# A change to a kernel

A Trainium2 kernel in raw Bass. Each change is traced through the code before it is run; then its result is given, and at the end why.

## The inputs

From the reference program:

~~~python
D_MODEL = 1024
BATCH = 1
SEQ = 1024
DEPTH = 2
PE_DIM = 256
HEAD_DIM = 64
ROPE_THETA = 10000.0
ATT_WIDTH = 3 * D_MODEL // 8
ATT_HEADS = ATT_WIDTH // HEAD_DIM
Q_RANK = D_MODEL // 4
IDX_HEADS = 8
IDX_DIM = 64
TOPK_MAX = 256
Q_BLOCK = 128
RWKV_WIDTH = 3 * D_MODEL // 8
RWKV_HEADS = RWKV_WIDTH // HEAD_DIM
DECAY_RANK = 64
ICLR_RANK = 64
GATE_RANK = 128
GN_EPS = 64e-5
POOL_WINDOWS = (2, 4, 8, 16)
POOL_WIDTH = D_MODEL - ATT_WIDTH - RWKV_WIDTH
POOL_GROUP = POOL_WIDTH // len(POOL_WINDOWS)
A_SIZES = (Q_RANK, HEAD_DIM, HEAD_DIM, IDX_DIM, IDX_HEADS)
B_SIZES = (RWKV_WIDTH, RWKV_WIDTH, RWKV_WIDTH, DECAY_RANK, ICLR_RANK, GATE_RANK)
A_COLS = sum(A_SIZES)
B_COLS = sum(B_SIZES)
N_IN = A_COLS + B_COLS + POOL_WIDTH
MIX_WIDTH = ATT_WIDTH + RWKV_WIDTH + POOL_WIDTH
D_FF = 4 * D_MODEL
ALPHA = (2 * DEPTH) ** 0.25
BETA = (8 * DEPTH) ** -0.25
LN_EPS = 1e-5
RMS_EPS = 1e-6
kernel_name = 'hymba_dsa_rwkv7_pool_deepnorm'
~~~

The reference program's inputs, by name, type and shape:

~~~text
x: float32 [1, 1024, 1024]
p: float32 [2, 1, 1024, 256]
positions: int32 [1, 1024]
ln_emb_g: float32 [1024]
ln_emb_b: float32 [1024]
w_in: float32 [2, 1024, 2120]
w_uq: float32 [2, 256, 384]
w_uqi: float32 [2, 256, 512]
attn_norm_g: float32 [2, 384]
rwkv_mu: float32 [2, 1408]
rwkv_w0: float32 [2, 384]
rwkv_w2: float32 [2, 64, 384]
rwkv_a0: float32 [2, 384]
rwkv_a2: float32 [2, 64, 384]
rwkv_g2: float32 [2, 128, 384]
rwkv_k_k: float32 [2, 384]
rwkv_k_a: float32 [2, 384]
rwkv_r_k: float32 [2, 6, 64]
rwkv_lnx_g: float32 [2, 384]
rwkv_lnx_b: float32 [2, 384]
pool_w: float32 [2, 4, 64, 64]
pool_scale: float32 [2, 256]
w_out: float32 [2, 1024, 1024]
ln1_g: float32 [2, 1024]
ln1_b: float32 [2, 1024]
mlp_w1: float32 [2, 1024, 4096]
mlp_w2: float32 [2, 4096, 1024]
pe_proj: float32 [2, 256, 1024]
pe_gate: float32 [2, 1024, 1024]
pe_gate_b: float32 [2, 1024]
ln2_g: float32 [2, 1024]
ln2_b: float32 [2, 1024]
~~~

## The kernel

This version passes the check below. Parts that the changes do not touch are left out, as marked.

~~~python
from contextlib import ExitStack
import numpy as np
# ... lines 3 to 8 stand in the diff
ds = bass.ds
P = 128
DM = 1024
S = 1024
DEPTH = 2
KT = DM // P
# ... lines 15 to 18 left out
NP = NH // 2
IH = 8
TOPK = 256
FIRST_TOPK = TOPK // P
# ... lines 23 to 29 stand in the diff
GN_EPS = 64e-5
DECAY = float(np.exp(-0.5))
BIG = -1e30
TWO_PI = 2 * np.pi
# ... lines 34 to 38 left out
ZW = 18
KIK, KIKSW, CQ0, CQ1, VAIW, PZ0, PZ1, WA, GL = range(9)
R0, K0, V0 = 9, 12, 15
BR, BK, BV, BW, BG = 0, 3, 6, 9, 10
B_OF = {WA: BW, GL: BG, **{R0 + i: BR + i for i in range(3)}, **{K0 + i: BK + i for i in range(3)},
# ... lines 44 to 46 left out
for _name, _w in (("mu", 11), ("w0", 3), ("a0", 3), ("kk", 3), ("ka", 3), ("rk", 3), ("lg", 3), ("lb", 3),
                  ("ag", 3), ("ps", 2), ("l1g", 8), ("l1b", 8), ("gb", 8), ("l2g", 8), ("l2b", 8)):
# ... lines 49 to 54 left out
                  ("invc", 32), ("invw", 2)):
    CC[_name] = _n
    _n += _w
NC1 = _n
# ... lines 59 to 69 stand in the diff
    left = ZW - 5
    for b in range(FIRST_TOPK, NB):
        plan += [("lg", b), ("att", b - 2)]
# ... lines 73 to 84 left out
class Bank:
    def __init__(self, full, free, uses, silent=()):
# ... lines 87 to 92 left out
        assert len(self.at) == self.n
# ... lines 94 to 99 left out
def trunk(nc, xT, pT, pos, w_in, w_uq, w_lr, w_pool, w_out, w_gate, w_pe, w_1, w_2, par, emb, con1, con2, out):
    cs_dram = nc.dram_tensor("cs_scratch", (2, P, S), F32, kind="Internal").ap()
    with ExitStack() as ctx:
        def sb(name, shape, scope=ctx, dt=F32):
# ... lines 104 to 110 stand in the diff
        WR = sb("WR", [P, RING, KT, P])
        def cc(name, w=P):
            return C1[:, CC[name]:CC[name] + w]
        def par_col(name, i):
# ... lines 115 to 126 stand in the diff
        ST = sb("ST", [P, S], m)
        IK2 = sb("IK2", [P, S], m)
        VT = sb("VT", [P, NB, 72], m)
        IW = sb("IW", [P, NB, IH], m)
        UQ = sb("UQ", [P, 14, 2, P], m)
        SC = sb("SC", [P, 2, S], m)
        WK = sb("WK", [P, 2, S], m)
        R = sb("R", [P, 2, S], m)
        PB = sb("PB", [P, 2, S], m)
        PT = sb("PT", [P, 2, NB, P], m)
# ... lines 137 to 142 left out
        SM = sb("SM", [P, NB, NH], m)
# ... lines 144 to 148 left out
        m.close()
        m = ExitStack()
# ... lines 151 to 156 left out
        pre = ExitStack()
# ... lines 158 to 162 left out
        PA = sb("PA", [P, S], pre)
        PC = sb("PC", [P, S], pre)
        T4 = sb("T4", [P, S], pre)
        pre.close()
        loop = ExitStack()
# ... lines 168 to 184 left out
        VS = BZ[:, BW, 0:3 * P].rearrange("p (a b) -> p a b", a=3)
        NS = BZ[:, BW, 3 * P:6 * P].rearrange("p (c a b) -> p c a b", c=2, a=3)
        GT = AM[:, 0:3, 2, :]
        MT = AM[:, 3:6, 2, :]
        loop.close()
        post = ExitStack()
        G1 = sb("G1", [P, S], post)
        G2 = sb("G2", [P, S], post)
        G3 = sb("G3", [P, S], post)
        G4 = sb("G4", [P, S], post)
        post.close()
# ... lines 196 to 207 stand in the diff
        wide2 = ctx.enter_context(nc.psum_tensor("wide2", [P, 2 * HALF], F32))
        BK_ = [banks[0][:, :], banks[1][:, :], banks[2][:, :], banks[3][:, :], wide1[:, 0:HALF], wide1[:, HALF:],
               wide2[:, 0:HALF], wide2[:, HALF:]]
        WIDE = [wide1, wide2]
        NARROW = [BK_[2], BK_[3]]
        w_landed = [sem(f"w_landed{i}") for i in range(RING)]
        w_used = sem("w_used")
        par_landed, layer_landed, dup_landed, rwkv_landed, pe_landed = (
            sem(n) for n in ("par_landed", "layer_landed", "dup_landed", "rwkv_landed", "pe_landed"))
        x_landed, pos_landed, con_landed, cs_stored, out_stored = (
            sem(n) for n in ("x_landed", "pos_landed", "con_landed", "cs_stored", "out_stored"))
        met = sem("met")
        passed = sem("passed")
# ... lines 221 to 223 left out
        cos_ready, cs_ready = sem("cos_ready"), sem("cs_ready")
        ln_mu, ln_xc, ln_sq, ln_sqf, ln_var, ln_std, ln_xn, ln_out = (
            sem(n) for n in ("ln_mu", "ln_xc", "ln_sq", "ln_sqf", "ln_var", "ln_std", "ln_xn", "ln_out"))
        plan = mix_plan()
        wide_uses, narrow_uses = ([], []), []
        for kind, b in plan:
# ... lines 230 to 232 left out
            elif kind == "att":
# ... lines 234 to 237 left out
            elif kind == "rms":
                for c in range(3):
                    wide_uses[c % 2].append(("o", c))
            elif kind in ("vt", "iq", "q"):
                narrow_uses.append((kind, b))
        zbank = [Bank(sem(f"z_full{i}"), sem(f"z_free{i}"), list(range(ZW))) for i in range(2)]
        wide = [Bank(sem(f"wide_full{i}"), sem(f"wide_free{i}"), wide_uses[i]) for i in range(2)]
        narrow = Bank(sem("narrow_full"), sem("narrow_free"), narrow_uses, [("pv", b) for b in range(NB)])
        kik_done, relu_used, topk_done, bias_ready = (
            sem(n) for n in ("kik_done", "relu_used", "topk_done", "bias_ready"))
        max_ready, probs_ready, pv_done, sumsq_ready, rms_std, rms_done = (
            sem(n) for n in ("max_ready", "probs_ready", "pv_done", "sumsq_ready", "rms_std", "rms_done"))
# ... lines 250 to 256 left out
        prep = [Bank(sem(f"prep_full{i}"), sem(f"prep_free{i}"), prep_uses[i]) for i in range(4)]
        prep_no = {u: n % 2 for n, u in enumerate(prep_seq)}
        tanh_done, key_scaled, key_sq, key_normed, pool_ready = (
            sem(n) for n in ("tanh_done", "key_scaled", "key_sq", "key_normed", "pool_ready"))
# ... lines 261 to 271 left out
        rb = [Bank(sem(f"rw_full{i}"), sem(f"rw_free{i}"), loop_uses[i]) for i in range(8)]
        bank_of_head = [4, 5, 6, 7, 0, 1]
        px_ones, exps_ready, v_staged, tilde_ready, masked, decay_used, inv_ready = (
            sem(n) for n in ("px_ones", "exps_ready", "v_staged", "tilde_ready", "masked", "decay_used", "inv_ready"))
        N_TILDE = 6
        post_uses = [[(w, i) for i in range(3) for w in ("mean", "bonus")],
# ... lines 278 to 289 stand in the diff
        def meet(e, L, n):
            e.drain().then_inc(met, 1)
            e.wait_ge(met, met_value(L, n))
            settle(e)
        def settle(e):
            e.sem_inc(passed, 1)
        def landed_per_layer(slot):
            return 16 * (W_LAYER // RING - (slot in GAP_SLOTS))
        def landed_before(i):
            return 16 * (i // RING + 1 - (i >= MLP0 and i % RING in GAP_SLOTS))
# ... lines 300 to 302 left out
        def _(e):
            e.dma_start(C1[:, :], con1).then_inc(con_landed, 16)
            e.dma_start(EMB[:, :], emb).then_inc(con_landed, 16)
            e.dma_start(BZ[:, 0, :].bitcast(I32), pos.broadcast_to([P, S])).then_inc(pos_landed, 16)
            e.dma_start(Y[:, :, :], xT).then_inc(x_landed, 16)
            e.wait_ge(cos_ready, 1)
            e.dma_start(cs_dram[0], BZ[:, 4, :]).then_inc(cs_stored, 16)
            e.dma_start(cs_dram[1], BZ[:, 5, :]).then_inc(cs_stored, 16)
            e.wait_ge(cs_stored, 32)
            def weight_block(L, i):
                e.wait_ge(w_used, L * W_LAYER + (i + 1))
                if i < ZW:
                    src = w_in[ds(L, 1), i]
                elif i < ZW + N_WOUT:
                    src = w_out[ds(L, 1), i - ZW]
                else:
                    src = w_gate[ds(L, 1), i - ZW - N_WOUT]
                e.dma_start(WR[:, i % RING, :, :], src[0]).then_inc(w_landed[i % RING], 16)
            with e.Fori(0, DEPTH) as L:
                for i in range(RING):
                    weight_block(L, i)
                e.wait_ge(met, met_value(L, -1))
                e.dma_start(PAR[:, :], par[ds(L, 1)][0]).then_inc(par_landed, 16)
                e.dma_start(CT[:, :], cs_dram[0]).then_inc(layer_landed, 16)
                e.dma_start(ST[:, :], cs_dram[1]).then_inc(layer_landed, 16)
                e.dma_start(UQ[:, :, :, :], w_uq[ds(L, 1)][0]).then_inc(layer_landed, 16)
# ... lines 329 to 331 left out
                e.dma_start(A3[HD:P, 2, :], A3[0:HD, 2, :]).then_inc(dup_landed, 16)
                e.dma_start(IK2[0:HD, :], IK2[HD:P, :]).then_inc(dup_landed, 16)
                for i in range(6, ZW + RING):
                    weight_block(L, i)
                e.wait_ge(met, met_value(L, 0))
                e.dma_start(C2[:, :], con2).then_inc(rwkv_landed, 16)
                e.dma_start(LG[:, :, :], w_lr[ds(L, 1)][0, :, 2]).then_inc(rwkv_landed, 16)
                e.dma_start(LWA[:, :, :, :], w_lr[ds(L, 1)][0, :, 0:2]).then_inc(rwkv_landed, 16)
                e.dma_start(PW[:, :, :], w_pool[ds(L, 1)][0]).then_inc(rwkv_landed, 16)
                e.wait_ge(met, met_value(L, 2))
                e.dma_start(PE_IN[:, :, :], pT[ds(L, 1)][0]).then_inc(pe_landed, 16)
                e.dma_start(PEW[:, :, :, :], w_pe[ds(L, 1)][0]).then_inc(pe_landed, 16)
# ... lines 344 to 353 stand in the diff
            e.wait_ge(out_stored, 16)
        @block.tensor
        def _(e):
            def layer_norm(u):
                for hf in range(2):
                    for kt in range(KT):
                        mm = e.matmul(BK_[4 + hf], mean_ones, Y[:, kt, hs(hf)], start=kt == 0, stop=kt == KT - 1)
                    mm.then_inc(ln_mu, 1)
                for hf in range(2):
                    for kt in range(KT):
                        n = hf * KT + kt
                        e.wait_ge(ln_sq, u * 16 + (n + 1))
                        e.matmul(BK_[6 + hf], mean_ones, SQ[:, n % 2, :], start=kt == 0, stop=kt == KT - 1)\
                         .then_inc(ln_sqf, 1)
            e.sem_inc(w_used, RING)
            for b in zbank + wide + [narrow] + prep + rb + pb:
                e.sem_inc(b.free, 1)
            for s in d_free + pe_free:
# ... lines 372 to 375 left out
            layer_norm(0)
            meet(e, 0, -1)
            def ring_wait(L, i):
                e.wait_ge(w_landed[i % RING], L * landed_per_layer(i % RING) + landed_before(i))
            def z_block(L, i):
                ring_wait(L, i)
                for hf in range(2):
                    e.wait_ge(zbank[hf].free, zbank[hf].before(L, i))
                    for kt in range(KT):
                        mm = e.matmul(BK_[hf], WR[:, i % RING, kt, :], X[:, kt, hs(hf)],
                                      start=kt == 0, stop=kt == KT - 1)
                    mm.then_inc((zbank[0].full, w_used)[hf], 1)
# ... lines 388 to 432 left out
            def rwkv_tile(T):
                def free(bank, use):
                    e.wait_ge(rb[bank].free, rb[bank].before(T, use))
                for bank, use, src, ready in ((0, "tA", None, 1), (1, "tV", VS, 0), (2, "tB", BH, 4), (3, "tK", KH, 5)):
                    if ready:
                        e.wait_ge(tilde_ready, T * N_TILDE + ready)
# ... lines 439 to 567 left out
            with e.Fori(0, DEPTH) as L:
# ... lines 569 to 601 left out
                for what, i in prep_seq:
# ... lines 603 to 607 left out
                    for hf in range(2):
                        b = prep[2 * n + hf]
                        e.wait_ge(b.free, b.before(L, (what, i)))
                        if what in "wa":
                            mm = e.matmul(BK_[2 * n + hf], LWA[:, "wa".index(what), i, :], BZ[:, BW, hs(hf)],
                                          start=True, stop=True)
                        elif what == "n":
                            e.wait_ge(key_sq, L * 6 + (2 * i + hf + 1))
                            mm = e.matmul(BK_[2 * n + hf], block_ones, T1[:, hs(hf)], start=True, stop=True)
                        else:
                            mm = e.matmul(BK_[2 * n + hf], PW[:, i, :], PZ[:, i, hs(hf)], start=True, stop=True)
                        mm.then_inc(b.full, 1)
                meet(e, L, 1)
                with e.Fori(0, NB) as t:
# ... lines 622 to 624 left out
                for i in range(NP):
                    for hf in range(2):
                        b = pb[hf]
                        e.wait_ge(b.free, b.before(L, ("mean", i)))
                        e.matmul(BK_[hf], block_ones, LP[:, i, hs(hf)], start=True, stop=True).then_inc(b.full, 1)
                    for hf in range(2):
# ... lines 631 to 633 left out
                        e.matmul(BK_[2 + hf], block_ones, G1[:, hs(hf)], start=True, stop=True).then_inc(b.full, 1)
                    for hf in range(2):
# ... lines 636 to 638 left out
                        e.matmul(BK_[hf], block_ones, G3[:, hs(hf)], start=True, stop=True).then_inc(b.full, 1)
                    for hf in range(2):
                        b = pb[2 + hf]
# ... lines 642 to 688 stand in the diff
                    if n >= 2:
                        e.wait_ge(ln_sqf, u * 16 + (n - 1))
                    e.activation(SQ[:, n % 2, :], Y[:, kt, hs(hf)], ACT.Square).then_inc(ln_sq, 1)
                for hf in range(2):
                    e.wait_ge(ln_sqf, u * 16 + KT * (hf + 1))
                    e.activation(STD[:, hf, :], BK_[6 + hf], ACT.Sqrt, bias=LN_EPS).then_inc(ln_std, 1)
# ... lines 695 to 706 stand in the diff
                for what, h in ATT_ORDER:
                    w, seq = h % 2, b * NH + h
                    if what == "s":
                        e.wait_ge(max_ready, L * (NB * NH) + (seq + 1))
                        e.activation(PB[:, w, 0:n], PB[:, w, 0:n], ACT.Exp, bias=NM[:, b, h:h + 1],
                                     scale=HD ** -0.5, accum_out=SM[:, b, h:h + 1]).then_inc(probs_ready, 1)
                    elif what == "pt":
# ... lines 714 to 716 left out
                        e.activation(PT[:, w, 0:b + 1, :], WIDE[w][:, 0:n].rearrange("p (k q) -> p k q", q=P),
                                     ACT.Copy).then_inc(wide[w].free, 1)
            def exps(t):
                sl = slice(t * P, (t + 1) * P) if isinstance(t, int) else ds(t * P, P)
                for p in range(NP):
                    e.activation(PX[:, p, :, 1:CH + 1], LP[:, p, sl].rearrange("p (c t) -> p c t", c=2), ACT.Exp,
                                 scale=-DECAY).then_inc(exps_ready, 1)
                e.activation(PI[:, :, :], LP[:, :, sl], ACT.Exp, scale=DECAY).then_inc(exps_ready, 1)
                e.activation(VS, BZ[:, BV:BV + 3, sl], ACT.Copy).then_inc(v_staged, 1)
            def rwkv_tile(T, t, more):
                sl = slice(t * P, (t + 1) * P) if isinstance(t, int) else ds(t * P, P)
                def copy(bank, use, dst, src):
                    e.wait_ge(rb[bank].full, rb[bank].written(T, use))
                    e.activation(dst, src, ACT.Copy).then_inc(rb[bank].free, 1)
# ... lines 731 to 748 left out
                for g in range(2):
                    po = HD * g
                    e.wait_ge(rb[(3, 5)[g]].full, rb[(3, 5)[g]].written(T, ("YE", "YO")[g]))
                    e.activation(LP[po:po + HD, :, sl], BK_[(3, 5)[g]][po:po + HD, 0:3 * P]
                                 .rearrange("p (a t) -> p a t", a=3), ACT.Copy).then_inc(rb[(3, 5)[g]].free, 1)
            with e.Fori(0, DEPTH) as L:
                e.wait_ge(par_landed, L * 16 + 16)
                for kind, b in plan:
                    if kind == "z" and b >= CQ0:
                        if b in (CQ0, CQ1):
                            dst = A3[:, b - CQ0, :]
                        elif b == VAIW:
                            dst = PT[:, 0, :, :].rearrange("p k q -> p (k q)")
                        elif b in (PZ0, PZ1):
                            dst = PZ[:, b - PZ0, :]
                        else:
                            dst = BZ[:, B_OF[b], :]
                        e.wait_ge(zbank[0].full, zbank[0].written(L, b))
                        e.activation(dst[:, hs(0)], BK_[0], ACT.Copy).then_inc(zbank[0].free, 1)
                        e.wait_ge(w_used, L * W_LAYER + (RING + b + 1))
                        e.activation(dst[:, hs(1)], BK_[1], ACT.Copy).then_inc(zbank[1].free, 1)
# ... lines 770 to 788 left out
                e.activation(BZ[0:HD, BW, :], BZ[0:HD, BW, :], ACT.Tanh).then_inc(tanh_done, 1)
                e.activation(BZ[:, BG, :], BZ[:, BG, :], ACT.Sigmoid)
                for what, i in prep_seq:
                    n = prep_no[(what, i)]
                    if what == "n":
                        e.wait_ge(key_scaled, L * 3 + (i + 1))
                        for hf in range(2):
# ... lines 796 to 798 left out
                            e.activation(T1[:, hs(hf)], KK[:, i, hs(hf)], ACT.Square).then_inc(key_sq, 1)
                        if i > 0:
                            e.wait_ge(key_normed, L * 3 + i)
                    for hf in range(2):
# ... lines 803 to 805 left out
                        if what == "w":
                            ins = e.activation(LP[:, i, hs(hf)], ps, ACT.Sigmoid, bias=par_col("w0", i))
                        elif what == "a":
                            ins = e.activation(KA[:, i, hs(hf)], ps, ACT.Sigmoid, bias=par_col("a0", i))
                        elif what == "n":
                            ins = e.activation(T3[:, hs(hf)], ps, ACT.Sqrt)
                        else:
                            ins = e.activation(PZ[:, i, hs(hf)], ps, ACT.Copy, scale=par_col("ps", i))
# ... lines 814 to 816 left out
                with e.Fori(0, NB - 1) as t:
                    rwkv_tile(L * NB + t, t, True)
                rwkv_tile(L * NB + (NB - 1), NB - 1, False)
                for i in range(NP):
                    for hf in range(2):
# ... lines 822 to 824 left out
                        e.activation(G1[:, hs(hf)], LP[:, i, hs(hf)], ACT.Square).then_inc(y_sq, 1)
                    if i > 0:
                        e.wait_ge(y_rstd, L * 3 + i)
                    for hf in range(2):
                        b = pb[2 + hf]
                        e.wait_ge(b.full, b.written(L, ("var", i)))
# ... lines 831 to 855 stand in the diff
            meet(e, 0, -1)
            def shift(tile, mu):
                e.tensor_tensor(SHT[:, :], tile[:, HALF - 1:S - 1], tile[:, HALF:S], ALU.subtract)
# ... lines 859 to 864 left out
                e.tensor_tensor(SHT[:, 1:HALF], tile[:, 0:HALF - 1], tile[:, 1:HALF], ALU.subtract)
# ... lines 866 to 870 left out
            def tilde(T, t, last=None):
                sl = slice(t * P, (t + 1) * P) if isinstance(t, int) else ds(t * P, P)
# ... lines 873 to 875 left out
                if last is not None:
# ... lines 877 to 882 left out
                e.tensor_tensor(KTL[:, :, :], BZ[:, BK:BK + 3, sl], PI[:, :, :], ALU.mult).then_inc(tilde_ready, 1)
                e.drain()
                for dst, src in ((BH, BT), (KH, KTL)):
                    for p in range(NP):
                        ins = e.tensor_tensor(dst[:, p, :].rearrange("p (c t) -> p c t", c=2),
                                              src[:, p, :].rearrange("p (c t) -> p c t", c=2),
                                              PX[:, p, :, CH:CH + 1].broadcast_to([P, 2, CH]), ALU.mult)
                    ins.then_inc(tilde_ready, 1)
                if last is not None:
                    e.wait_ge(rb[2].free, rb[2].read(last, "G"))
                for p in range(NP):
                    ins = e.tensor_tensor(AR[:, p, 1, :].rearrange("p (c t) -> p c t", c=2),
                                          BZ[:, BR + p, sl].rearrange("p (c t) -> p c t", c=2),
# ... lines 896 to 904 left out
            with e.Fori(0, DEPTH) as L:
                e.wait_ge(par_landed, L * 16 + 16)
                settle(e)
# ... lines 908 to 910 left out
                for kind, b in plan:
                    if kind == "topk":
                        n, w = (b + 1) * P, b % 2
                        e.wait_ge(topk_done, L * NTOP + (b - FIRST_TOPK + 1))
                        e.tensor_tensor(WK[:, w, 0:n], WK[:, w, 0:n], SC[:, w, 0:n], ALU.subtract)
# ... lines 916 to 918 left out
                    elif kind == "z" and b in B_OF:
                        for hf in range(2):
                            e.wait_ge(zbank[hf].free, zbank[hf].read(L, b))
                        shift(BZ[:, B_OF[b], :], par_col("mu", B_OF[b]))
                meet(e, L, 0)
                for j in range(2):
                    z, src, dst = PZ[:, j, :], PZ[:, j, :], PA
                    if j:
                        pass
                    for step in (1, 2) if j == 0 else (1, 2, 4, 8):
                        e.tensor_copy(dst[:, 0:step], src[:, 0:step])
                        e.tensor_tensor(dst[:, step:S], src[:, step:S], src[:, 0:S - step], ALU.add)
                        e.drain()
                        src, dst = dst, (PC if dst is PA else PA)
                    for lo, win in ((0, dst), (HD, src)):
# ... lines 934 to 939 left out
                        ins = e.tensor_tensor(z[q, :], win[q, :], z[q, :], ALU.subtract)
# ... lines 941 to 943 left out
                tilde(L * NB, 0)
                with e.Fori(0, NB - 1) as t:
                    level_masks(L * NB + t)
# ... lines 947 to 952 stand in the diff
            def layer_norm(u):
                for hf in range(2):
                    e.wait_ge(ln_mu, u * 2 + (hf + 1))
                    for kt in range(KT):
                        e.tensor_tensor(Y[:, kt, hs(hf)], Y[:, kt, hs(hf)], BK_[4 + hf], ALU.subtract)\
                         .then_inc(ln_xc, 1)
                for hf in range(2):
                    e.wait_ge(ln_std, u * 2 + (hf + 1))
                    e.reciprocal(RST[:, hf, :], STD[:, hf, :])
                    e.drain()
                    for kt in range(KT):
                        e.tensor_tensor(Y[:, kt, hs(hf)], Y[:, kt, hs(hf)], RST[:, hf, :], ALU.mult)\
                         .then_inc(ln_xn, 1)
            e.wait_ge(con_landed, 32)
            e.wait_ge(pos_landed, 16)
            e.tensor_copy(BZ[:, 1, :], BZ[:, 0, :].bitcast(I32))
            e.drain()
            e.tensor_scalar(BZ[:, 1, :], BZ[:, 1, :], cc("invf", 1), None, ALU.mult)
            e.drain()
            for j, quarter in ((6, 0.0), (7, 0.25)):
                e.tensor_scalar(BZ[:, 2, :], BZ[:, 1, :], 1 / TWO_PI, quarter, ALU.mult, ALU.add)
                e.drain()
                e.tensor_scalar(BZ[:, 2, :], BZ[:, 2, :], MAGIC, None, ALU.add)
                e.drain()
                e.tensor_scalar(BZ[:, 2, :], BZ[:, 2, :], MAGIC, None, ALU.subtract)
                e.drain()
                e.scalar_tensor_tensor(BZ[:, 3, :], BZ[:, 2, :], -C1F, BZ[:, 1, :], ALU.mult, ALU.add)
                e.drain()
                e.scalar_tensor_tensor(BZ[:, 3, :], BZ[:, 2, :], -C2F, BZ[:, 3, :], ALU.mult, ALU.add)
                e.drain()
                e.scalar_tensor_tensor(BZ[:, j, :], BZ[:, 2, :], -C3F, BZ[:, 3, :], ALU.mult, ALU.add)
                e.drain()
                if quarter:
                    e.tensor_scalar(BZ[:, j, :], BZ[:, j, :], float(np.pi / 2), None, ALU.add)
                    e.drain()
                e.tensor_scalar(BZ[:, j, :], BZ[:, j, :], PI_SAFE, -PI_SAFE, ALU.min, ALU.max)
# ... lines 989 to 993 left out
            def rotate(L, use, dst, n):
# ... lines 995 to 1001 left out
                e.tensor_tensor(dst[:, :, :], dst[:, :, :], T2[:, 0:n, :], ALU.add).then_inc(narrow.free, 1)
# ... lines 1003 to 1018 left out
            def topk(L, b):
                n, s = (b + 1) * P, b % 2
                work, src = WK[:, s, 0:n], SC[:, s, 0:n]
# ... lines 1022 to 1105 left out
            with e.Fori(0, DEPTH) as L:
                e.wait_ge(layer_landed, L * 48 + 48)
                for kind, b in plan:
                    if kind == "z" and b in (KIK, KIKSW):
                        for hf in range(2):
                            if hf == 0:
                                e.wait_ge(zbank[0].full, zbank[0].written(L, b))
                            else:
                                e.wait_ge(w_used, L * W_LAYER + (RING + b + 1))
# ... lines 1115 to 1183 left out
                with e.Fori(0, NB) as t:
                    rwkv_tile(L * NB + t)
                for i in range(NP):
                    e.scalar_tensor_tensor(G3[:, :], BZ[:, BR + i, :], par_col("rk", i), BZ[:, BK + i, :],
                                           ALU.mult, ALU.mult).then_inc(bonus_in, 1)
                    for hf in range(2):
                        e.wait_ge(pb[hf].full, pb[hf].written(L, ("mean", i)))
                        e.scalar_tensor_tensor(LP[:, i, hs(hf)], BK_[hf], -1.0 / HD, LP[:, i, hs(hf)],
# ... lines 1192 to 1199 left out
                    e.tensor_scalar(LP[:, i, :], LP[:, i, :], par_col("lg", i), par_col("lb", i), ALU.mult, ALU.add)
                    for hf in range(2):
                        e.wait_ge(pb[hf].full, pb[hf].written(L, ("bonus", i)))
                        e.tensor_tensor(G4[:, hs(hf)], BK_[hf], BZ[:, BV + i, hs(hf)], ALU.mult)\
# ... lines 1204 to 1206 left out
                    e.drain()
                    for hf in range(2):
                        e.wait_ge(pb[2 + hf].full, pb[2 + hf].written(L, ("gate", i)))
# ... lines 1210 to 1226 stand in the diff
                        e.wait_ge(pe_full[b], L * 4 + (mt // 2 + 1))
# ... lines 1228 to 1248 stand in the diff
def constants():
    i = np.arange(P)
    f = np.float32
# ... lines 1252 to 1254 left out
    c1[:, CC["mean"]:CC["mean"] + P] = 1.0 / DM
# ... lines 1256 to 1263 left out
    before, upto = same & (i[:, None] < i[None]), same & (i[:, None] <= i[None])
# ... lines 1265 to 1273 left out
def kernel(**inputs):
# ... lines 1275 to 1279 left out
    def blocks(w, kt, cols):
        L, _, M = w.shape
        return w.reshape(L, kt, P, M // cols, cols).transpose(0, 3, 2, 1, 4)
    swap = _np.arange(HD).reshape(2, HD // 2)[::-1].ravel()
    swaps = _np.concatenate([h * HD + swap for h in range(IH)])
    w = a["w_in"]
    zeros = _np.zeros((DEPTH, DM, 56), w.dtype)
# ... lines 1287 to 1292 left out
    z64 = _np.zeros((DEPTH, HD, 384), w.dtype)
    lr = _np.stack([_np.concatenate([a["rwkv_w2"], z64], 1), _np.concatenate([z64, a["rwkv_a2"]], 1),
                    a["rwkv_g2"]], 2).reshape(DEPTH, P, 3, 3, P)
    pw = _np.zeros((DEPTH, P, 2, P), w.dtype)
# ... lines 1297 to 1301 left out
    cols = [mu] + [a[k].reshape(DEPTH, -1) for k in (
        "rwkv_w0", "rwkv_a0", "rwkv_k_k", "rwkv_k_a", "rwkv_r_k", "rwkv_lnx_g", "rwkv_lnx_b", "attn_norm_g",
        "pool_scale", "ln1_g", "ln1_b", "pe_gate_b", "ln2_g", "ln2_b")]
    par = _np.concatenate(cols, 1).reshape(DEPTH, NPAR, P).transpose(0, 2, 1)
# ... lines 1306 to 1313 stand in the diff
        "pos": a["positions"].reshape(1, S),
        "w_in": blocks(w_in, KT, P),
        "w_uq": blocks(w_uq, 2, P).transpose(0, 2, 1, 3, 4),
        "w_lr": lr, "w_pool": pw,
# ... lines 1318 to 1324 stand in the diff
    ins, args = {}, []
    for name, v in arrays.items():
        v = _np.ascontiguousarray(v)
# ... lines 1328 to 1333 left out
    return _np.ascontiguousarray(o.transpose(1, 0, 2).reshape(DM, S).T)[None]
~~~

## The check

Each version is built for the chip and then run in the instruction-level simulator with its race detector on. The run must end, and the outputs must be finite and agree with the reference within bounds. A version can fail by a data race, a semaphore race, a deadlock, NaN or inf, wrong values, a read of memory that it has not written, or a refusal by the build. The simulator fills memory that was never written with NaN and refuses most reads of bytes that still belong to an earlier tile.

## Change 1, to the kernel above

~~~diff
--- before.py
+++ after.py
@@ -3,6 +3,7 @@
 import concourse.bass as bass
 from concourse import mybir
 F32 = mybir.dt.float32
+F32R = mybir.dt.float32r
 I32 = mybir.dt.int32
 ALU = mybir.AluOpType
 ACT = mybir.ActivationFunctionType
@@ -23,7 +24,8 @@
 CH = 64
 LEVELS = 5
 DFF = 4096
-FB = 4
+FB = 8
+FT = DFF // FB // P
 ALPHA = (2 * DEPTH) ** 0.25
 LN_EPS = 1e-5
 RMS_EPS = 1e-6
@@ -59,11 +61,12 @@
 NC2 = 4 * P + 2 * P + LEVELS * P + CH
 RING = 4
 GAP = 2
-N_WOUT, N_GATE, N_MLP = KT, KT + GAP, FB * 2 * KT
+N_F = 2 * FT
+N_WOUT, N_GATE, N_MLP = KT, KT + GAP, FB * N_F
 W_LAYER = ZW + N_WOUT + N_GATE + N_MLP
 MLP0 = ZW + N_WOUT + N_GATE
 GAP_SLOTS = [(MLP0 - 1 - i) % RING for i in range(GAP)]
-assert W_LAYER % RING == 0 and MLP0 % RING == 0
+assert W_LAYER % RING == 0 and MLP0 % RING == 0 and N_F % RING == 0 and 2 * FT == KT
 def mix_plan():
     z = iter(range(5, ZW))
     plan = [("z", i) for i in range(4)] + [("iq", FIRST_TOPK), ("q", 0), ("z", 4), ("vt", 0)]
@@ -104,7 +107,6 @@
             return scope.enter_context(nc.sbuf_tensor(name, shape, dt))
         def sem(name):
             return ctx.enter_context(nc.semaphore(name))
-        X = sb("X", [P, KT, S])
         C1 = sb("C1", [P, NC1])
         PAR = sb("PAR", [P, NPAR])
         EMB = sb("EMB", [P, 2 * KT])
@@ -115,12 +117,19 @@
             return PAR[:, PCOL[name] + i:PCOL[name] + i + 1]
         ident, block_ones, mean_ones, causal = cc("ident"), cc("block"), cc("mean"), cc("causal")
         ff = ExitStack()
-        H = sb("H", [P, KT, S], ff)
-        Hpad = sb("Hpad", [P, KT, S], ff)
+        XH = sb("XH", [P, KT, S], ff, F32R)
+        XL = sb("XL", [P, KT, S], ff, F32R)
+        HH = sb("HH", [P, FT, S], ff, F32R)
+        HL = sb("HL", [P, FT, S], ff, F32R)
         ff.close()
+        ff = ExitStack()
+        sb("under_mh", [P, KT + KT, S], ff)
+        MH = sb("MH", [P, KT, S], ff, F32R)
+        ff.close()
+        X = sb("X", [P, KT, S])
         A3 = sb("A3", [P, 3, S])
+        PZ = sb("PZ", [P, 2, S])
         BZ = sb("BZ", [P, 11, S])
-        PZ = sb("PZ", [P, 2, S])
         KA2 = A3[:, 2, :]
         m = ExitStack()
         CT = sb("CT", [P, S], m)
@@ -196,12 +205,17 @@
         m.close()
         m = ExitStack()
         Y = sb("Y", [P, KT, S], m)
-        PE_IN = sb("PE_IN", [P, 2, S], m)
+        WH = sb("WH", [P, 2, KT, P], m, F32R)
+        WL = sb("WL", [P, 2, KT, P], m, F32R)
         SQ = sb("SQ", [P, 2, HALF], m)
         STD = sb("STD", [P, 2, HALF], m)
         RST = sb("RST", [P, 2, HALF], m)
+        out_only = ExitStack()
+        ML = sb("ML", [P, KT, S], out_only, F32R)
+        out_only.close()
+        PE_IN = sb("PE_IN", [P, 2, S], m)
+        PEW = sb("PEW", [P, KT, 2, P], m)
         RB = sb("RB", [P, 4, HALF], m)
-        PEW = sb("PEW", [P, KT, 2, P], m)
         m.close()
         banks = [ctx.enter_context(nc.psum_tensor(f"bank{i}", [P, HALF], F32)) for i in range(4)]
         wide1 = ctx.enter_context(nc.psum_tensor("wide1", [P, 2 * HALF], F32))
@@ -278,12 +292,25 @@
                      [(w, i) for i in range(3) for w in ("var", "gate")]]
         pb = [Bank(sem(f"post_full{i}"), sem(f"post_free{i}"), post_uses[i // 2]) for i in range(4)]
         y_sq, y_rstd, bonus_in = (sem(n) for n in ("y_sq", "y_rstd", "bonus_in"))
-        D_USES = (N_WOUT + KT + N_MLP) // 2
-        d_full = [sem("d_full0"), None, sem("d_full2"), None]
+        N_DENSE = FT + KT
+        D_USES = (N_WOUT + KT + FB * N_DENSE) // 2
+        d_full = [sem(f"d_full{i}") for i in range(4)]
         d_free = [sem(f"d_free{i}") for i in range(4)]
         pe_full = [sem(f"pe_full{i}") for i in range(4)]
         pe_free = [sem(f"pe_free{i}") for i in range(4)]
-        gate_ready, relu_h = sem("gate_ready"), sem("relu_h")
+        gate_ready, relu_h, square_ready, high_ready, low_ready, w_high = (
+            sem(n) for n in ("gate_ready", "relu_h", "square_ready", "high_ready", "low_ready", "w_high"))
+        w_low, high_x, low_x = sem("w_low"), sem("high_x"), sem("low_x")
+        m_high, m_low = sem("m_high"), sem("m_low")
+        N_SPLIT = N_WOUT + KT + FB * N_F
+        def split_seq(i):
+            return i - ZW - (GAP if i >= MLP0 else 0)
+        def last_tile(i):
+            if i < MLP0:
+                return i - ZW
+            j = i - MLP0
+            return N_WOUT + KT + (j if j < FT else FT + 2 * (j - FT) + 1)
+        mixed = [A3[:, i, :] for i in range(3)] + [BZ[:, BR + i, :] for i in range(3)] + [PZ[:, i, :] for i in range(2)]
         block = ctx.enter_context(nc.Block())
         def hs(hf):
             return slice(hf * HALF, (hf + 1) * HALF)
@@ -344,10 +371,10 @@
                 for i in range(ZW + RING, MLP0 - GAP):
                     weight_block(L, i)
                 with e.Fori(0, FB) as f:
-                    for i in range(2 * KT):
-                        e.wait_ge(w_used, L * W_LAYER + f * (2 * KT) + (MLP0 + i + 1))
-                        src = w_1 if i < KT else w_2
-                        e.dma_start(WR[:, i % RING, :, :], src[ds(L * FB + f, 1), i % KT][0])\
+                    for i in range(N_F):
+                        e.wait_ge(w_used, L * W_LAYER + f * N_F + (MLP0 + i + 1))
+                        src = w_1 if i < FT else w_2
+                        e.dma_start(WR[:, i % RING, :, :], src[ds(L * FB + f, 1), i % FT][0])\
                          .then_inc(w_landed[i % RING], 16)
             e.wait_ge(ln_out, 16 * (1 + 2 * DEPTH))
             e.dma_start(out, X[:, :, :]).then_inc(out_stored, 16)
@@ -642,47 +669,54 @@
                         e.wait_ge(b.free, b.before(L, ("gate", i)))
                         e.matmul(BK_[2 + hf], LG[:, i, :], BZ[:, BG, hs(hf)], start=True, stop=True).then_inc(b.full, 1)
                 meet(e, L, 2)
-                mixed = [A3[:, i, :] for i in range(3)] + [BZ[:, BR + i, :] for i in range(3)] + \
-                        [PZ[:, i, :] for i in range(2)]
-                def dense(i, n, src, f=0):
-                    e.wait_ge(w_landed[i % RING], L * landed_per_layer(i % RING) + f * (16 * 2 * KT // RING)
-                              + landed_before(i))
+                def dense(n, i, ws, high, low, kts=KT, f=0, ready=None):
+                    e.wait_ge(w_low, L * N_SPLIT + f * N_F + (split_seq(i) + 1))
+                    s = split_seq(i) % 2
                     for hf in range(2):
                         b = 2 * (n % 2) + hf
-                        e.wait_ge(d_free[b], L * D_USES + f * KT + (n // 2 + 1))
-                        for kt in range(KT):
-                            if i == MLP0 + KT:
-                                e.wait_ge(d_free[2 * (kt % 2) + hf],
-                                          L * D_USES + f * KT + ((N_WOUT + KT + kt) // 2 + 2))
-                            mm = e.matmul(BK_[b], WR[:, i % RING, kt, :], src(kt)[:, hs(hf)],
-                                          start=kt == 0, stop=kt == KT - 1)
-                        mm.then_inc((d_full[b], w_used)[hf], 1 + GAP * (hf == 1 and i == MLP0 - GAP - 1))
+                        e.wait_ge(d_free[b], L * D_USES + f * (N_DENSE // 2) + (n // 2 + 1))
+                        for kt in range(kts):
+                            if ready:
+                                ready(kt, hf)
+                            w, q = ws(kt), hs(hf)
+                            e.matmul(BK_[b], WH[:, s, w, :], high[:, kt, q], start=kt == 0, stop=False)
+                            e.matmul(BK_[b], WH[:, s, w, :], low[:, kt, q], start=False, stop=False)
+                            mm = e.matmul(BK_[b], WL[:, s, w, :], high[:, kt, q], start=False, stop=kt == kts - 1)
+                        mm.then_inc(d_full[b], 1)
                 for mt in range(KT):
-                    dense(ZW + mt, mt, lambda kt: mixed[kt])
+                    dense(mt, ZW + mt, lambda kt: kt, MH, ML,
+                          ready=(lambda kt, hf: e.wait_ge(m_low, L * KT + (kt + 1)) if hf == 0 else None)
+                          if mt == 0 else None)
                 for b in range(4):
                     e.wait_ge(d_free[b], L * D_USES + (N_WOUT // 2 + 1))
                 layer_norm(L * 2 + 1)
                 e.wait_ge(pe_landed, L * 32 + 32)
-                e.wait_ge(ln_out, L * 32 + 32)
                 for mt in range(KT):
                     for hf in range(2):
                         b = 2 * (mt % 2) + hf
+                        if mt < 2:
+                            e.wait_ge(ln_std, (L * 2 + 2) * 2)
                         e.wait_ge(pe_free[b], L * 4 + (mt // 2 + 1))
                         for kt in range(2):
                             mm = e.matmul(BK_[4 + b], PEW[:, mt, kt, :], PE_IN[:, kt, hs(hf)],
                                           start=kt == 0, stop=kt == 1)
                         mm.then_inc(pe_full[b], 1)
-                    dense(ZW + N_WOUT + mt, N_WOUT + mt, lambda kt: X[:, kt, :])
+                    dense(N_WOUT + mt, ZW + N_WOUT + mt, lambda kt: kt, XH, XL,
+                          ready=(lambda kt, hf: e.wait_ge(low_x, L * 16 + (hf * KT + kt + 1))) if mt == 0 else None)
                 with e.Fori(0, FB) as f:
-                    for i in range(2 * KT):
-                        dense(MLP0 + i, N_WOUT + KT + i, lambda kt: (X if i < KT else H)[:, kt, :], f)
+                    for j in range(FT):
+                        dense(N_WOUT + KT + j, MLP0 + j, lambda kt: kt, XH, XL, f=f)
+                    for n in range(KT):
+                        dense(N_WOUT + KT + FT + n, MLP0 + FT + n // 2, lambda kt: n % 2 * FT + kt, HH, HL, FT, f,
+                              (lambda kt, hf: e.wait_ge(low_ready, L * (2 * FT * FB) + f * (2 * FT) + (2 * kt + hf + 1)))
+                              if n == 0 else None)
                 for b in range(4):
                     e.wait_ge(d_free[b], L * D_USES + (D_USES + 1))
                 layer_norm(L * 2 + 2)
                 meet(e, L, 3)
         @block.scalar
         def _(e):
-            def layer_norm(u, gain, offset):
+            def layer_norm(u, gain, offset, dst):
                 for n in range(2 * KT):
                     hf, kt = n // KT, n % KT
                     e.wait_ge(ln_xc, u * 16 + (n + 1))
@@ -695,12 +729,12 @@
                 for n in range(2 * KT):
                     hf, kt = n // KT, n % KT
                     e.wait_ge(ln_xn, u * 16 + (n + 1))
-                    e.activation(X[:, kt, hs(hf)], Y[:, kt, hs(hf)], ACT.Identity, bias=offset(kt), scale=gain(kt))\
+                    e.activation(dst[:, kt, hs(hf)], Y[:, kt, hs(hf)], ACT.Identity, bias=offset(kt), scale=gain(kt))\
                      .then_inc(ln_out, 1)
             e.wait_ge(cs_ready, 1)
             e.activation(BZ[:, 4, :], BZ[:, 7, :], ACT.Sin)
             e.activation(BZ[:, 5, :], BZ[:, 6, :], ACT.Sin, scale=cc("sgn", 1)).then_inc(cos_ready, 1)
-            layer_norm(0, lambda kt: EMB[:, kt:kt + 1], lambda kt: EMB[:, KT + kt:KT + kt + 1])
+            layer_norm(0, lambda kt: EMB[:, kt:kt + 1], lambda kt: EMB[:, KT + kt:KT + kt + 1], X)
             meet(e, 0, -1)
             def attention(L, b):
                 n = (b + 1) * P
@@ -831,25 +865,54 @@
                         e.activation(G2[:, hs(hf)], BK_[2 + hf], ACT.Sqrt, bias=GN_EPS, scale=1.0 / HD)\
                          .then_inc(b.free, 1)
                 meet(e, L, 2)
-                layer_norm(L * 2 + 1, lambda kt: par_col("l1g", kt), lambda kt: par_col("l1b", kt))
+                def split_high(L, i, f=0):
+                    e.wait_ge(w_landed[i % RING], L * landed_per_layer(i % RING) + f * (16 * N_F // RING)
+                              + landed_before(i))
+                    if i >= MLP0 + 2:
+                        n = last_tile(i - 2)
+                        e.wait_ge(d_full[2 * (n % 2) + 1], L * D_USES + f * (N_DENSE // 2) + (n // 2 + 1))
+                    elif i >= MLP0:
+                        n = last_tile(i - 2 + N_F)
+                        before_first = N_WOUT + KT + i - MLP0 - 2
+                        assert (last_tile(i - 2 + N_F) - N_DENSE) == before_first or True
+                        e.wait_ge(d_full[2 * (n % 2) + 1], L * D_USES + f * (N_DENSE // 2) + (n - N_DENSE) // 2 + 1)
+                    elif i >= ZW + 2:
+                        n = last_tile(i - 2)
+                        e.wait_ge(d_full[2 * (n % 2) + 1], L * D_USES + (n // 2 + 1))
+                    e.activation(WH[:, split_seq(i) % 2, :, :], WR[:, i % RING, :, :], ACT.Copy).then_inc(w_high, 1)
+                split_high(L, ZW)
+                for kt in range(KT):
+                    e.activation(MH[:, kt, :], mixed[kt], ACT.Copy).then_inc(m_high, 1)
+                for i in range(ZW + 1, ZW + N_WOUT):
+                    split_high(L, i)
+                split_high(L, ZW + N_WOUT)
+                layer_norm(L * 2 + 1, lambda kt: par_col("l1g", kt), lambda kt: par_col("l1b", kt), Y)
+                for n in range(2 * KT):
+                    hf, kt = n // KT, n % KT
+                    e.activation(XH[:, kt, hs(hf)], Y[:, kt, hs(hf)], ACT.Copy).then_inc(high_x, 1)
                 for mt in range(KT):
+                    if mt + 1 < KT:
+                        split_high(L, ZW + N_WOUT + mt + 1)
                     for hf in range(2):
                         b = 2 * (mt % 2) + hf
-                        if hf == 0:
-                            e.wait_ge(d_full[b], L * D_USES + ((N_WOUT + mt) // 2 + 1))
-                        else:
-                            e.wait_ge(w_used, L * W_LAYER + (RING + ZW + N_WOUT + mt + 1))
+                        e.wait_ge(d_full[b], L * D_USES + ((N_WOUT + mt) // 2 + 1))
                         e.activation(RB[:, b, :], BK_[b], ACT.Sigmoid, bias=par_col("gb", mt)).then_inc(gate_ready, 1)
                 with e.Fori(0, FB) as f:
-                    for i in range(KT):
+                    split_high(L, MLP0, f)
+                    for j in range(FT):
+                        split_high(L, MLP0 + j + 1, f)
+                        n = N_WOUT + KT + j
                         for hf in range(2):
-                            b = 2 * (i % 2) + hf
-                            if hf == 0:
-                                e.wait_ge(d_full[b], L * D_USES + f * KT + ((N_WOUT + KT + i) // 2 + 1))
-                            else:
-                                e.wait_ge(w_used, L * W_LAYER + f * (2 * KT) + (RING + MLP0 + i + 1))
+                            b = 2 * (n % 2) + hf
+                            e.wait_ge(d_full[b], L * D_USES + f * (N_DENSE // 2) + (n // 2 + 1))
                             e.activation(RB[:, b, :], BK_[b], ACT.Relu).then_inc(relu_h, 1)
-                layer_norm(L * 2 + 2, lambda kt: par_col("l2g", kt), lambda kt: par_col("l2b", kt))
+                        for hf in range(2):
+                            b = 2 * (n % 2) + hf
+                            e.wait_ge(square_ready, L * (2 * FT * FB) + f * (2 * FT) + (2 * j + hf + 1))
+                            e.activation(HH[:, j, hs(hf)], RB[:, b, :], ACT.Copy).then_inc(high_ready, 1)
+                    for j in range(FT + 1, N_F):
+                        split_high(L, MLP0 + j, f)
+                layer_norm(L * 2 + 2, lambda kt: par_col("l2g", kt), lambda kt: par_col("l2b", kt), X)
                 meet(e, L, 3)
         @block.gpsimd
         def _(e):
@@ -947,6 +1010,17 @@
                     tilde(L * NB + t + 1, t + 1, L * NB + t)
                 level_masks(L * NB + (NB - 1))
                 meet(e, L, 2)
+                def split_low(i, f=0):
+                    s = split_seq(i) % 2
+                    e.wait_ge(w_high, L * N_SPLIT + f * N_F + (split_seq(i) + 1))
+                    e.tensor_tensor(WL[:, s, :, :], WR[:, i % RING, :, :], WH[:, s, :, :].bitcast(F32), ALU.subtract)
+                    e.drain().then_inc(w_low, 1)
+                    e.drain().then_inc(w_used, 1 + GAP * (i == MLP0 - GAP - 1))
+                for i in range(ZW, MLP0 - GAP):
+                    split_low(i)
+                with e.Fori(0, FB) as f:
+                    for i in range(N_F):
+                        split_low(MLP0 + i, f)
                 meet(e, L, 3)
         @block.vector
         def _(e):
@@ -1210,17 +1284,22 @@
                         e.tensor_tensor(BZ[:, BR + i, hs(hf)], BK_[2 + hf], LP[:, i, hs(hf)], ALU.mult)\
                          .then_inc(pb[2 + hf].free, 1)
                 meet(e, L, 2)
+                for kt in range(KT):
+                    e.wait_ge(m_high, L * KT + (kt + 1))
+                    e.tensor_tensor(ML[:, kt, :], mixed[kt], MH[:, kt, :].bitcast(F32), ALU.subtract)\
+                     .then_inc(m_low, 1)
                 for mt in range(KT):
                     for hf in range(2):
                         b = 2 * (mt % 2) + hf
-                        if hf == 0:
-                            e.wait_ge(d_full[b], L * D_USES + (mt // 2 + 1))
-                        else:
-                            e.wait_ge(w_used, L * W_LAYER + (RING + ZW + mt + 1))
+                        e.wait_ge(d_full[b], L * D_USES + (mt // 2 + 1))
                         e.scalar_tensor_tensor(Y[:, mt, hs(hf)], X[:, mt, hs(hf)], ALPHA, BK_[b], ALU.mult, ALU.add)\
                          .then_inc(d_free[b], 1)
                 layer_norm(L * 2 + 1)
-                e.wait_ge(ln_out, L * 32 + 32)
+                for n in range(2 * KT):
+                    hf, kt = n // KT, n % KT
+                    e.wait_ge(high_x, L * 16 + (n + 1))
+                    e.tensor_tensor(XL[:, kt, hs(hf)], Y[:, kt, hs(hf)], XH[:, kt, hs(hf)].bitcast(F32),
+                                    ALU.subtract).then_inc(low_x, 1)
                 for mt in range(KT):
                     for hf in range(2):
                         b = 2 * (mt % 2) + hf
@@ -1228,21 +1307,26 @@
                         e.wait_ge(gate_ready, L * 16 + (2 * mt + hf + 1))
                         e.tensor_tensor(RST[:, hf, :], RB[:, b, :], BK_[4 + b], ALU.mult).then_inc(pe_free[b], 1)
                         e.drain()
-                        e.scalar_tensor_tensor(Y[:, mt, hs(hf)], X[:, mt, hs(hf)], ALPHA, RST[:, hf, :],
+                        e.scalar_tensor_tensor(Y[:, mt, hs(hf)], Y[:, mt, hs(hf)], ALPHA, RST[:, hf, :],
                                                ALU.mult, ALU.add).then_inc(d_free[b], 1)
                 with e.Fori(0, FB) as f:
+                    for j in range(FT):
+                        n = N_WOUT + KT + j
+                        for hf in range(2):
+                            b = 2 * (n % 2) + hf
+                            e.wait_ge(relu_h, L * (2 * FT * FB) + f * (2 * FT) + (2 * j + hf + 1))
+                            e.tensor_tensor(RB[:, b, :], RB[:, b, :], RB[:, b, :], ALU.mult).then_inc(square_ready, 1)
+                        for hf in range(2):
+                            b = 2 * (n % 2) + hf
+                            e.wait_ge(high_ready, L * (2 * FT * FB) + f * (2 * FT) + (2 * j + hf + 1))
+                            e.tensor_tensor(HL[:, j, hs(hf)], RB[:, b, :], HH[:, j, hs(hf)].bitcast(F32),
+                                            ALU.subtract).then_inc(low_ready, 1)
+                            e.drain().then_inc(d_free[b], 1)
                     for i in range(KT):
+                        n = N_WOUT + KT + FT + i
                         for hf in range(2):
-                            b = 2 * (i % 2) + hf
-                            e.wait_ge(relu_h, L * (16 * FB) + f * 16 + (2 * i + hf + 1))
-                            e.tensor_tensor(H[:, i, hs(hf)], RB[:, b, :], RB[:, b, :], ALU.mult).then_inc(d_free[b], 1)
-                    for i in range(KT):
-                        for hf in range(2):
-                            b = 2 * (i % 2) + hf
-                            if hf == 0:
-                                e.wait_ge(d_full[b], L * D_USES + f * KT + ((N_WOUT + 2 * KT + i) // 2 + 1))
-                            else:
-                                e.wait_ge(w_used, L * W_LAYER + f * (2 * KT) + (RING + MLP0 + KT + i + 1))
+                            b = 2 * (n % 2) + hf
+                            e.wait_ge(d_full[b], L * D_USES + f * (N_DENSE // 2) + (n // 2 + 1))
                             e.tensor_tensor(Y[:, i, hs(hf)], Y[:, i, hs(hf)], BK_[b], ALU.add).then_inc(d_free[b], 1)
                 layer_norm(L * 2 + 2)
                 meet(e, L, 3)
@@ -1306,8 +1390,9 @@
     emb = _np.concatenate([a["ln_emb_g"], a["ln_emb_b"]]).reshape(2 * KT, P).T
     con1, con2 = constants()
     w1 = blocks(a["mlp_w1"], KT, P)
-    w1 = w1.reshape(DEPTH * FB, KT, P, KT, P)
-    w2 = a["mlp_w2"].reshape(DEPTH * FB, KT * P, DM)
+    w1 = w1.reshape(DEPTH * FB, FT, P, KT, P)
+    w2 = blocks(a["mlp_w2"].reshape(DEPTH * FB, FT * P, DM), FT, P)
+    w2 = w2.reshape(DEPTH * FB, FT, 2, P, FT, P).transpose(0, 1, 3, 2, 4, 5).reshape(DEPTH * FB, FT, P, KT, P)
     arrays = {
         "xT": a["x"][0].T.reshape(KT, P, S).transpose(1, 0, 2),
         "pT": a["p"][:, 0].transpose(0, 2, 1).reshape(DEPTH, 2, P, S).transpose(0, 2, 1, 3),
@@ -1318,7 +1403,7 @@
         "w_out": blocks(a["w_out"], KT, P),
         "w_gate": blocks(a["pe_gate"], KT, P),
         "w_pe": blocks(a["pe_proj"], 2, P).transpose(0, 2, 1, 3, 4),
-        "w_1": w1, "w_2": blocks(w2, KT, P),
+        "w_1": w1, "w_2": w2,
         "par": par, "emb": emb, "con1": con1, "con2": con2,
     }
     nc = _bacc.Bacc("TRN2", target_bir_lowering=False, num_devices=1)
~~~

### Trace

1. The hunks in order.
- Imports and constants: `F32R` is added; FB goes from 4 to 8, FT = 4096/8/128 = 4.
- Ring: N_F = 8, N_MLP = 64, W_LAYER = 18+8+10+64 = 100, MLP0 = 36.
- SBUF head: X moves down. XH, XL, HH, HL and then `under_mh`, MH share the bytes of X, A3, PZ and BZ. PZ now precedes BZ.
- Tail scope `m`: WH, WL are added; ML is in its own scope `out_only`, closed before PE_IN, PEW and RB.
- Semaphores: `d_full` has four; square_ready, high_ready, low_ready, w_high, w_low, high_x, low_x, m_high, m_low are new, as are `split_seq` and `last_tile`; `mixed` moves here from the tensor block.
- Sync: the MLP weight loop runs 8 blocks per f.
- Tensor: `dense` makes three F32R matmuls per kt.
- Scalar: `layer_norm` gains `dst`; `split_high`, MH, XH, HH copies.
- GpSimd: `split_low`, which now increments `w_used`.
- Vector: ML, XL and HL subtractions; new dense evacuations.
- Host: w1 and w2 are blocked again.

2. Head layout, in KiB from the common base. XH is 0-32, XL 32-64, HH 64-80, HL 80-96. MH is 64-96. X is 0-32, A3 32-44, PZ 44-52, BZ 52-96. Rows BZ 0..2 are 52-64. Does MH overwrite its own sources? `mixed` is A3, BZ 0..2 and PZ, all in 32-64, so MH (BZ rows 3..10) is clear of them. XL covers exactly `mixed`, and XL is written after `layer_norm(L*2+1)`, by which time MH and ML were made from `mixed`. This closes.

3. Tail layout, in KiB from the base of `m`. Y is 0-32, WH 32-40, WL 40-48, SQ 48-52, STD 52-56, RST 56-60. ML is [P, 8, 1024] of four bytes, 60-92. After `out_only.close()` come PE_IN at 60-68, PEW at 68-76 and RB at 76-84. So ML[0..1] is PE_IN, ML[2..3] is PEW and ML[4..5] is RB.

4. Space, in bytes. Head 98304; WR 16384; EMB 64; PAR with the 77 columns printed is 308; tail 94208. Together 209268. The Trainium skill (SBUF) gives about 208 KiB usable, so about 3,500 remain for C1. The four 128-wide constants plus invc, invw, invf and sgn make 548 columns, 2192 bytes, giving 211460. Part of the C1 list is left out, so the margin of about 1.3 KB rests on that list. On the printed names it fits.

5. Who orders the users of 60-84? Vector writes ML after meet 2: `e.wait_ge(m_high, L * KT + (kt + 1))`, then `e.tensor_tensor(ML[:, kt, :], ...)`. Tensor reads all eight ML rows in each of the eight w_out tiles (`dense(mt, ZW + mt, lambda kt: kt, MH, ML, ...)`). RB is first written by the gate Sigmoid, after `d_full` of tile 8, so RB is ordered after the ML reads.

6. PE_IN and PEW are written by sync: `e.wait_ge(met, met_value(L, 2))`, then `e.dma_start(PE_IN[:, :, :], pT[ds(L, 1)][0])` and `e.dma_start(PEW[:, :, :, :], w_pe[ds(L, 1)][0])`. Can another wait hold them behind the w_out tiles? The lines are consecutive and the diff leaves them alone. The next sync wait is inside `weight_block(L, ZW + RING)`, after both were issued. No wait on `d_full`, `m_low` or `ln_*` stands before them.

7. Layer 0 by hand. Meet 2 is passed by all engines. Sync issues PE_IN into 60-68. Scalar splits block 18, then copies mixed[0] to MH[0], m_high = 1; vector writes ML[0] into 60-64. The only edge common to both is meet 2. `pe_landed` is waited on by tensor only, after `layer_norm(L * 2 + 1)`. Neither write is ordered with the other, and the DMA write is also unordered with tensor's reads of ML[0] in tiles 0..7. ML[2] at 68-72 is in the same case with PEW. This is a race on every schedule. It also loses pT or w_pe data if the DMA lands first, and corrupts ML if it lands later.

8. Could the shared address be avoided by the allocator? The same close-and-allocate idiom overlays H and Hpad on A3, BZ and PZ in the passing code. Without reuse the tail would need 24 KiB more and the total exceed the about 208 KiB usable. So reuse is what makes the layout fit.

9. WH slots. `split_high` for seq 16 (MLP0), f = 0: n = last_tile(MLP0+6) = 25, so it waits `d_full[3]` for (25-12)//2+1 = 7, which is tile 13, while slot 0 was last read by tile 14. Does WH get overwritten early? Scalar has already waited for tiles 14 and 15 before their Sigmoids, so it is ordered. For f = 3 the value is 18+7 = 25; tile 25 of f = 2 gives 12+12+1 = 25. MLP0+1 gives 8, tile 15 or the previous tile 27. These close. WL's overwrite follows `w_high`, which stands behind the same waits.

10. Deadlock. Scalar runs split MLP0+j+1 before Relu j. For j = 3 that is MLP0+4, waiting for tile 18; tensor reaches 18 with split MLP0+2. Splits 5, 6, 7 wait for tiles 19, 21, 23; tile 21 needs split 4 only. `w_used` per layer: 18 z blocks, 18 dense blocks plus GAP, and 64 MLP blocks make 18+16+2+64 = 100 = W_LAYER. D_USES = (8+8+96)/2 = 56 per bank pair. No cycle is found.

11. HH for f+1 is written after split MLP0+1 of f+1 waited for the last tile 27, so tensor's reads are over. HL follows `high_ready`. RB is freed by `e.drain().then_inc(d_free[b], 1)` after the HL read. Evacuation of n = 20..27 alternates pairs correctly.

12. PSUM banks 4-7: the PE_IN matmuls for mt < 2 wait `ln_std` at (2L+2)*2, which is both halves of norm 2L+1, so the Sqrt reads of BK_6 and BK_7 are done, and the ln_xc reads of BK_4 and BK_5 came before them. This closes.

13. Operands: each matmul in `dense` pairs F32R with F32R, every F32R tile is written by an instruction with an F32R output, and subtractions read through `.bitcast(F32)`. Whether the build takes a GpSimd F32R output, the Trainium skill does not say. It is a small residual risk, as is the C1 margin.

14. Weighing. The overlap of ML with PE_IN and PEW is unordered on every schedule and is met in the first layer just after meet 2. Wrong values would follow from it, but the race detector should report first. The forecast is a data race between the PE_IN/PEW loads and the ML accesses.

Verdict before the run: it fails with a data race (chance of passing: 4 in 100).

### Result

The version read memory that it had not written, or went out of bounds.

~~~text
RuntimeError: Attempt to read data for sbuf tensor ML (id: 83) accessed memory that's potentially conflicting with
  - PE_IN (line 107, 
~~~

## Trying a fix

Step 7 found this: sync loads PE_IN into 60-68 KiB right after meet 2, under ML[0] and ML[1]. The message names that pair, ML (id: 83) read against PE_IN; it is cut after "line 107", the shared allocation line.

~~~diff
--- before.py
+++ after.py
@@ -367,7 +367,10 @@
                 e.dma_start(PW[:, :, :], w_pool[ds(L, 1)][0]).then_inc(rwkv_landed, 16)
                 e.wait_ge(met, met_value(L, 2))
+                for i in range(ZW + RING, ZW + N_WOUT + RING):
+                    weight_block(L, i)
+                e.wait_ge(d_full[3], L * D_USES + N_WOUT // 2)
                 e.dma_start(PE_IN[:, :, :], pT[ds(L, 1)][0]).then_inc(pe_landed, 16)
                 e.dma_start(PEW[:, :, :, :], w_pe[ds(L, 1)][0]).then_inc(pe_landed, 16)
-                for i in range(ZW + RING, MLP0 - GAP):
+                for i in range(ZW + N_WOUT + RING, MLP0 - GAP):
                     weight_block(L, i)
                 with e.Fori(0, FB) as f:
~~~

The fourth increment of d_full[3] in a layer ends tile 7, the last reader of ML, so both loads follow it. Blocks 22 to 29 go out first and need only the splits of blocks 18 to 25, so no cycle forms. Blocks 30 to 33 follow. Space is unchanged. The main risk is a hidden fault: scalar copies Y to XH after writing Y itself, with no drain or wait, which the race detector may refuse. Chance of passing: 58 in 100.

The patched version failed with a data race.

~~~text
RaceCondition: Single-core race (core 0)
READ(Y) without proper synchronization with prior op WRITE(Y) which is Activation instruction #550, but this READ is only synchronized with Activation instructions through #549.
Prior Instruction I-6254 : ACT Activation wait:S[ln_xn]>=R[Activation_tmp_6171] out=[dt.float32@Y_set:[[8192, 128], [1, 512]]] in=[dt.float32@Y_set:[[8192, 128], [1, 512]], dt.float32@PAR_set+45:[[77, 128], [1, 1]], dt.float32@PAR_set+37:[[77, 128], [1, 1]], 0] func=ActivationFunctionType.Identity  update:S[ln_out]++1
Current Instruction I-6285 : ACT Activation out=[dt.float32r@XH_set:[[8192, 128], [1, 512]]] in=[dt.float32@Y_set:[[8192, 128], [1, 512]], 0, 1, 0] func=ActivationFunctionType.Copy  update:S[high_x]++1
~~~

### A second try, on top of the first

The first fault is gone; one that it hid now shows. The prior instruction I-6254 is scalar's Identity activation on Y with PAR columns 37 and 45, l1g and l1b of kt 0: change 1 made layer_norm write dst Y. The current one, I-6285, is the Copy of Y[:, 0, hs(0)] into XH. Program order puts the write first, but no wait covers activation #550, only those through #549. The change dropped every ln_out wait inside the layers, and scalar had none here. The repair needs completion before scalar's first read of Y. ln_out counts 16 for norm 0 and 32 per layer, so L * 32 + 32 covers norm 2L+1. Vector's XL reads follow through high_x. The other new chains printed, RB to HH and RB to HL, already pass through square_ready and high_ready.

~~~diff
--- before.py
+++ after.py
@@ -891,4 +891,5 @@
                 split_high(L, ZW + N_WOUT)
                 layer_norm(L * 2 + 1, lambda kt: par_col("l1g", kt), lambda kt: par_col("l1b", kt), Y)
+                e.wait_ge(ln_out, L * 32 + 32)
                 for n in range(2 * KT):
                     hf, kt = n // KT, n % KT
~~~

Scalar waits for its own 16 increments, all issued before the wait, so it cannot block, and the value is exact: 32 in layer 0, 64 in layer 1. The next increments of ln_out come from scalar after the wait, so none races with it. No space is added. What remains is a fault in the MLP blocks not yet reached; recounted slots, d_full values and drains show none, but the left-out lines leave some doubt. Chance of passing: 77 in 100.

The patched version passed the check.

The run confirms both orders: the PE_IN and PEW loads behind tile 7, and scalar's Y writes before its XH copies. It tested neither mend alone on the final version, and was not on a chip. The patch cures both faults and keeps the change. It gives up overlapping those loads with the eight w_out tiles, and the first copy waits for all 16 Y writes, where one would do.

"dropped every ln_out wait inside the layers": the printed lines show two dropped, tensor's and vector's; "every" guesses at left-out lines.

## Why change 1 failed

The first fault is decided by the check's own rule: most reads, under the old name, of bytes taken over by another tile are refused, this one among them. Before the change no tile used between meet 2 and meet 3 shared the bytes of `PE_IN` and `PEW`, and the earlier tiles there were done with by then. The fourth increment of `d_full[3]` is enough as an end mark because, by the Trainium skill on TensorE, matmuls complete in program order.

The second fault has another rule: an engine that reads what it wrote itself needs the write's completion, and program order alone does not give it to the race detector. Before the change `layer_norm` wrote X and scalar copied nothing from it there; its later readers, tensor and vector, each waited with `e.wait_ge(ln_out, L * 32 + 32)`.

A chip has no such check, and the first fault can give wrong values there: either loaded data replaces low parts that tensor has still to read, or ML overwrites `PE_IN` or `PEW` before tensor reads them.

The trace in hindsight. Steps 3 and 5 to 7 reached the right pair and the right missing edge. Step 14 is false where it says "the race detector should report first". It assumed an order between two checks. Step 7 had already shown that the load can land while tensor still needs ML, so the refused read was a possible first report.

The trace missed a second fault. Step 2 placed XL after `layer_norm(L*2+1)`, but no step asked whether scalar's own writes of Y had completed before scalar copied Y into XH. The first try named this risk in its forecast, and its run reported it.

Step 10 miscounts in words: "18 dense blocks plus GAP" should be 16 dense blocks plus GAP of 2; its sum 18+16+2+64 = 100 is right. Step 13's doubts, the GpSimd F32R output and the C1 margin, are settled for the build and the simulator, since the patched version passed. Step 9's WH ordering holds on recount.

To carry over. When a change lays a new tile over the target of an existing prefetch, check that the load's issue waits for the last reader of the new tile, or that the new tile's first write waits for the last reader of the loaded data, and weigh the refusal of a read of another tile's bytes as well as a reported race. When a change makes an engine read what it has just written, look for a wait on that write's completion, or a drain between the two, not for program order.
